# A change to a kernel

A Trainium2 kernel in raw Bass for eight cores. Each change is traced through the code before it is run; then its result is given, and at the end why.

## The inputs

From the reference program:

~~~python
D_MODEL = 1024
BATCH = 2
SEQ = 8192
DEPTH = 1
MEM_LEN = 256
CONV_CH = 512
CONV_WIDTH = 31
N_HEADS = 8
N_KV_HEADS = 2
HEAD_DIM = 64
GQ = N_HEADS // N_KV_HEADS
ATTN_W = N_HEADS * HEAD_DIM
KV_W = N_KV_HEADS * HEAD_DIM
WINDOW = 128
BLOCK = 128
D_MIX = CONV_CH + ATTN_W
D_IN = 2 * CONV_CH + ATTN_W + 2 * KV_W
MEM_HEADS = 4
MEM_HEAD_DIM = D_MODEL // MEM_HEADS
N_GROUPS = 4
EXPERTS_PER_GROUP = 4
N_EXPERTS = N_GROUPS * EXPERTS_PER_GROUP
TOP_K = 2
D_EXPERT = D_MODEL // 2
ALPHA = (2.0 * DEPTH) ** 0.25
BETA = (8.0 * DEPTH) ** -0.25
LN_EPS = 1e-5
kernel_name = 'hybrid_conformer_swa_sink_memory_hmoe'
def setup_inputs(seed: int = 0) -> dict:
    key = jax.random.key(seed)
    ks = jax.random.split(key, 26)
    L = DEPTH
    def nrm(k, shape, scale):
        return jax.random.normal(k, shape, jnp.float32) * scale
    return {
        'x': nrm(ks[0], (BATCH, SEQ, D_MODEL), 1.0),
        'mem': nrm(ks[1], (BATCH, MEM_LEN, D_MODEL), 1.0),
        'w_in': nrm(ks[2], (L, D_MODEL, D_IN), D_MODEL ** -0.5),
        'b_in': nrm(ks[3], (L, D_IN), 0.01),
        'w_dw': nrm(ks[4], (L, CONV_WIDTH, CONV_CH), CONV_WIDTH ** -0.5),
        'b_dw': nrm(ks[5], (L, CONV_CH), 0.01),
        'g_conv_norm': 1.0 + nrm(ks[6], (L, CONV_CH), 0.02),
        'b_conv_norm': nrm(ks[7], (L, CONV_CH), 0.01),
        'attn_sinks': nrm(ks[8], (L, N_HEADS), 0.5),
        'w_out': nrm(ks[9], (L, D_MIX, D_MODEL), BETA * D_MIX ** -0.5),
        'g_ln1': 1.0 + nrm(ks[10], (L, D_MODEL), 0.02),
        'b_ln1': nrm(ks[11], (L, D_MODEL), 0.01),
        'w_mq': nrm(ks[12], (L, D_MODEL, D_MODEL), D_MODEL ** -0.5),
        'w_mkv': nrm(ks[13], (L, D_MODEL, 2 * D_MODEL), D_MODEL ** -0.5),
        'w_mo': nrm(ks[14], (L, D_MODEL, D_MODEL), BETA * D_MODEL ** -0.5),
        'g_ln2': 1.0 + nrm(ks[15], (L, D_MODEL), 0.02),
        'b_ln2': nrm(ks[16], (L, D_MODEL), 0.01),
        'w_group': nrm(ks[17], (L, D_MODEL, N_GROUPS), D_MODEL ** -0.5),
        'b_group': nrm(ks[18], (L, N_GROUPS), 0.01),
        'w_router': nrm(ks[19], (L, N_GROUPS, D_MODEL, EXPERTS_PER_GROUP), D_MODEL ** -0.5),
        'b_router': nrm(ks[20], (L, N_GROUPS, EXPERTS_PER_GROUP), 0.01),
        'w_gate': nrm(ks[21], (L, N_EXPERTS, D_MODEL, D_EXPERT), D_MODEL ** -0.5),
        'w_up': nrm(ks[22], (L, N_EXPERTS, D_MODEL, D_EXPERT), D_MODEL ** -0.5),
        'w_down': nrm(ks[23], (L, N_EXPERTS, D_EXPERT, D_MODEL), BETA * D_EXPERT ** -0.5),
        'g_ln3': 1.0 + nrm(ks[24], (L, D_MODEL), 0.02),
        'b_ln3': nrm(ks[25], (L, D_MODEL), 0.01),
    }
~~~

## The kernel

This version passes the check below. Parts that the changes do not touch are left out, as marked.

~~~python
import numpy as np
from contextlib import ExitStack
import concourse.bass as bass
import concourse.mybir as mybir
from concourse.bass_utils import run_bass_kernel_spmd
F32, BF16 = mybir.dt.float32, mybir.dt.bfloat16
I32, U8, F16 = mybir.dt.int32, mybir.dt.uint8, mybir.dt.float16
ds = bass.ds
AF = mybir.ActivationFunctionType
ALU = mybir.AluOpType
AX = mybir.AxisListType
NCORES = 8
D = 1024
SEQ = 8192
TOK = 2048
NG = 4
GT = 512
HALO = 128
XW = HALO + TOK
# ... lines 20 to 23 left out
NRING = 4
NBLK = 47
EXPB = 24576
class T:
    __slots__ = ("ap", "w", "r", "dsem", "dcnt", "name", "wsame")
    def __init__(self, ap=None, name=""):
        self.ap = ap
        self.w = None
        self.r = {}
        self.dsem = None
        self.dcnt = 0
        self.name = name
# ... lines 36 to 42 left out
class Sched:
    def __init__(self, nc, stack):
# ... lines 45 to 52 left out
        pool = list(self.sem_pool)
# ... lines 54 to 61 left out
    def _collect(self, e, reads, writes):
        deps = {}
        def add(tok, raw):
            if tok is None:
                return
            sem, val = tok
            if sem is e.sem:
                if e.name == "pe":
                    return
            k = sem.name if hasattr(sem, "name") else id(sem)
            k = id(sem)
            if e.observed.get(k, 0) >= val:
                return
            if k not in deps or deps[k][1] < val:
                deps[k] = (sem, val)
        for t in reads:
            add(t.w, True)
        for t in writes:
            add(t.w, False)
            for tok in t.r.values():
                add(tok, False)
        waits = list(deps.values())
        for sem, val in waits:
            e.observed[id(sem)] = val
        return waits
    def op(self, eng, fn, reads=(), writes=(), inc=True, attach=True):
        e = self.engs[eng]
        waits = self._collect(e, reads, writes)
        if inc:
            e.count += 1
            tok = (e.sem, e.count)
        else:
            tok = (e.sem, e.count + 1)
        for t in reads:
            t.r[id(e.sem)] = tok
        for t in writes:
            t.w = tok
            t.r = {}
        esem = e.sem
        can_attach = attach and eng in ("act", "dve", "pool")
        def emit(h):
            ws = list(waits)
            last = ws.pop() if (ws and can_attach) else None
            for sem, val in ws:
                h.wait_ge(sem, val)
            ins = fn(h)
            if last is not None:
                ins._wait_ge(last[0], last[1])
# ... lines 110 to 120 stand in the diff
        st.dcnt += 1
        tok = (st.dsem, 16 * st.dcnt)
        for t in reads:
            t.r[id(st.dsem)] = tok
        for t in writes:
            t.w = tok
            t.r = {}
        if track:
            self.pending_dma[id(st.dsem)] = tok
        dsem = st.dsem
        def emit(h):
            for sem, val in waits:
                h.wait_ge(sem, val)
            fn(h).then_inc(dsem, 16)
        e.ops.append(emit)
    def wait_all_dma(self, eng="sp"):
# ... lines 137 to 143 left out
    def flush(self):
        self.wait_all_dma("sp")
# ... lines 146 to 154 left out
def build_program():
# ... lines 156 to 158 left out
        return dt(name, list(shape), dtype, kind="ExternalInput").ap()
    xT = din("xT", [D, XW])
    xtok = din("xtok", [TOK, D])
    flag = din("flag", [128, 1])
    memT = din("memT", [D, 256])
    w_in = din("w_in", [D, 1792])
    b_in = din("b_in", [128, 14])
    bv_rep = din("bv_rep", [128, 128])
    wdw = din("wdw", [128, 4 * 31])
    cpar = din("cpar", [128, 12])
    sinks = din("sinks", [128, 4])
    w_out = din("w_out", [D, D])
# ... lines 171 to 175 left out
    b_rt = din("b_rt", [128, 20])
    wexp = din("wexp", [16, 128, 12288])
    masks = din("masks", [128, 3 * 512])
    consts = din("consts", [128, 7 * 128])
    identf = din("identf", [128, 128])
    rconst = din("rconst", [128, 640])
    wbf = dt("wbf", [16 * 128 * 12288], BF16, kind="Internal").ap()
# ... lines 183 to 186 left out
    with ExitStack() as stack:
        S = Sched(nc, stack)
        ec = stack.enter_context
        def sb(name, shape, dtype, st=None):
            return (st or stack).enter_context(nc.sbuf_tensor(name, list(shape), dtype))
        banks = []
# ... lines 193 to 196 left out
        def bank():
            b = banks[bstate["i"] % 8]
            bstate["i"] += 1
            return b
        def mm(out_ap, outT_, lhsT, rhs, reads, start, stop):
            S.op("pe", lambda h: h.matmul(out_ap, lhsT=lhsT, rhs=rhs, start=start, stop=stop),
                 reads=reads, writes=[outT_], inc=stop)
        par_b_in = sb("p_b_in", [128, 14], F32)
        par_cpar = sb("p_cpar", [128, 12], F32)
        par_sinks = sb("p_sinks", [128, 4], F32)
        par_flag = sb("p_flag", [128, 1], F32)
        par_bv = sb("p_bv", [128, 128], F32)
        par_wdw = sb("p_wdw", [128, 4 * 31], F32)
        par_brt = sb("p_brt", [128, 20], F32)
        cst = sb("cst", [128, 7 * 128], BF16)
        idf = sb("idf", [128, 128], F32)
        par_t = T(name="params")
        ident_b = cst[:, 0:128]
        ones0 = cst[:, 128:256]
        ones1 = cst[:, 256:384]
        ones512 = cst[:, 384:512]
# ... lines 218 to 231 stand in the diff
             reads=[par_t], writes=[sinkexp_t])
        lg = sb("lg", [128, 16, 20], F32)
# ... lines 234 to 249 stand in the diff
        def layernorm(z_ap, z_t, nch, ones_ap, outs, tmp, ntok=GT, post=None):
            for c in range(nch):
# ... lines 252 to 300 left out
        def ln_tmps(st, pfx, nch):
# ... lines 302 to 307 left out
            tt_ = sb(pfx + "tt", [128, 2, GT], F32, st)
            return (zb, [T() for _ in range(nch)], z2b, [T() for _ in range(nch)], rstd, T(), nmr, nmr_t,
# ... lines 310 to 331 stand in the diff
            qb = sb("qb", [128, 4, GT], BF16, st)
            qb_t = T()
            kA = sb("kA", [128, 128 + GT], BF16, st)
            kB = sb("kB", [128, 128 + GT], BF16, st)
            kh_t, kb_t = T(), T()
            vz = sb("vz", [128, 5, 2, 128], BF16, st)
            vh_t, vb_t = T(), T()
            sg = sb("sg", [128, 2, GT], F32, st)
            sg_t = [T(), T()]
            yc = sb("yc", [128, 4, GT], F32, st)
            yc_t = [T() for _ in range(4)]
            lt = ln_tmps(st, "c", 4)
            pT = sb("pT", [128, 2, 4, GT], BF16, st)
            pT_t = [[T() for _ in range(4)] for _ in range(2)]
            den = sb("den", [128, 2, 2, GT], F32, st)
# ... lines 347 to 354 stand in the diff
            def mem_kv(n):
                w = wkv[n % 2]
                if n < 2:
                    for c in range(4):
                        pb, pb_t = bank()
# ... lines 360 to 365 left out
                else:
                    for mc in range(2):
                        pb, pb_t = bank()
# ... lines 369 to 371 left out
                        S.op("act", lambda h, pb=pb, mc=mc: h.activation(
                            out=vm[:, mc, (n - 2) * 512:(n - 1) * 512], in_=pb[:, :], func=AF.Copy),
                            reads=[pb_t], writes=[vm_t])
            S.op("pool", lambda h: h.memset(kA[:], 0.0), writes=[kh_t, kb_t])
# ... lines 376 to 483 stand in the diff
                              lambda c, gc=gc: ymix[:, c, gc], lambda c, g=g: ymT[c][g])], lt)
                def scores(b):
# ... lines 486 to 488 left out
                    for kv in range(2):
                        kX = kA if kv == 0 else kB
# ... lines 491 to 537 left out
                for b in range(4):
# ... lines 539 to 541 left out
                    pv(b)
                conv_ln()
# ... lines 544 to 559 stand in the diff
                      writes=[wmq_t[q4]], sem_tile=wmq_t[q4])
            for hf in range(2):
# ... lines 562 to 567 stand in the diff
                S.dma("sp", lng[:, i, :], lnrow[:, i * D:(i + 1) * D].to_broadcast([128, D]), writes=[],
                      sem_tile=lng_t)
# ... lines 570 to 580 stand in the diff
            x1T = sb("x1T", [128, 8, GT], BF16, st)
            x1T_t = T()
            qm = sb("qm", [128, 8, GT], BF16, st)
            qm_t = [T() for _ in range(8)]
# ... lines 585 to 587 left out
            rl_t = [T(), T()]
            x2T = sb("x2T", [128, 2, 8, 128], F32, st)
# ... lines 590 to 600 stand in the diff
                    for s_ in reversed(range(ns)):
                        i = step - s_
                        if 0 <= i < n:
                            stages[s_](i)
            def ln_stages(g, gi):
                lb = 2 * gi
                def s_b(q):
                    m = lnst[:, lb + q, :]
                    t_ = lnst_t[lb + q]
# ... lines 610 to 622 left out
                def s_d(q):
                    i = (4 * g + q) % NXT
                    S.op("dve", lambda h: h.tensor_tensor(out=xt[:, i, :], in0=xt[:, i, :], in1=lng[:, gi, :],
                                                          op=ALU.mult),
                         reads=[lng_t, xt_t[i]], writes=[xt_t[i]])
# ... lines 628 to 633 stand in the diff
                i = tt % NXT
                for hf in range(2):
# ... lines 636 to 642 stand in the diff
                m = lnst[:, lb + q, :]
                for hf in range(2):
                    S.op("dve", lambda h, hf=hf: h.bn_stats(out=m[:, 6 * hf:6 * hf + 6],
                                                            in_=xt[:, i, hf * 512:(hf + 1) * 512]),
                         reads=[xt_t[i]], writes=[lnst_t[lb + q]])
                S.op("dve", lambda h: h.bn_aggr(out=m[:, 12:14], in_=m[:, 0:12]), reads=[lnst_t[lb + q]],
                     writes=[lnst_t[lb + q]])
                S.op("dve", lambda h: h.tensor_scalar(m[:, 14:15], m[:, 13:14], EPS, None, op0=ALU.add),
                     reads=[lnst_t[lb + q]], writes=[lnst_t[lb + q]])
            def cast_x(g, q):
                i = (4 * g + q) % NXT
                S.op("act", lambda h: h.activation(out=xbf[:, q % 2, :], in_=xt[:, i, :], func=AF.Copy),
                     reads=[xt_t[i]], writes=[xbf_t[q % 2]])
# ... lines 656 to 662 stand in the diff
                    pv_ = pb[:, :].bitcast(BF16)
                    for k in range(8):
# ... lines 665 to 679 left out
            def s3(g):
# ... lines 681 to 708 left out
                for hd in range(4):
                    if hd + 1 < 4:
                        sc(hd + 1)
# ... lines 712 to 718 stand in the diff
                    cast_x(g, q)
                    S.dma("sp", x2b[tt * 128:(tt + 1) * 128, :], xbf[:, q % 2, :], reads=[xbf_t[q % 2]],
                          writes=[x2b_t[q % 2]], sem_tile=xbf_s[q % 2])
                    S.dma("sp", x2f[tt * 128:(tt + 1) * 128, :], xt[:, i, :], reads=[xt_t[i]],
                          writes=[x2f_t[q]], sem_tile=xt_s[q])
                return s_a, fin
            def router(g):
                for q in range(4):
                    tt = 4 * g + q
# ... lines 728 to 744 left out
                    pb, pb_t = bank()
                    for k in range(8):
                        mm(pb[:, 0:20], pb_t, x2T[:, b2, k, :], wrt[:, k, :], [x2T_t[b2][k // 4], lng_t],
# ... lines 748 to 754 stand in the diff
                              sem_tile=xt_l[tl % NXT])
            def run1(g):
# ... lines 757 to 761 left out
                s_a, fin = s4(g)
                skew(4, [s_a] + ln_stages(g, 2) + [fin])
# ... lines 764 to 771 stand in the diff
                s3(g)
                if g > 0:
                    router(g - 1)
                run4(g)
# ... lines 776 to 781 stand in the diff
            RB = (nc.sbuf_base + 31) // 32 * 32
# ... lines 783 to 791 stand in the diff
                S.dma("sp", lng3[:, i, :], lnrow[:, (4 + i) * D:(5 + i) * D].to_broadcast([128, D]), writes=[],
                      sem_tile=lng3_t)
            lng3_t.w = (lng3_t.dsem, 16 * lng3_t.dcnt)
            i48 = rc[:, 0:48]
            cj = rc[:, 48:52]
            koff = rc[:, 52:76]
# ... lines 798 to 916 left out
            V = sb("V", [1, 1152], F32, st)
# ... lines 918 to 922 left out
            def vop(fn, writes=()):
                S.op("dve", fn, reads=[V_t, Q_t, rc_t], writes=[V_t] + list(writes))
# ... lines 925 to 934 left out
            vop(lambda h: h.tensor_scalar(VI[:, 0:48], VI[:, 0:48], NRING - 1, None, op0=ALU.bitwise_and))
            vop(lambda h: h.tensor_scalar(slf, VI[:, 0:48], float(EXPB), float(RB), op0=ALU.mult, op1=ALU.add))
# ... lines 937 to 942 stand in the diff
                                                 op0=ALU.add, op1=ALU.add), writes=[tab_t])
            vop(lambda h: h.tensor_copy(out=tabL[:, :, 1], in_=slf), writes=[tab_t])
# ... lines 945 to 947 left out
            lregs = [nc.sync.alloc_register(f"l{i}") for i in range(2)]
            loff = bass.RuntimeValue.of_register_unchecked(lregs[0], min_val=0, max_val=15 * 128 * EXPB,
# ... lines 950 to 960 stand in the diff
            def gather_x(b):
                S.dmaf("pool", lambda h: h.indirect_dma_start(
                    out=xg[:, b % 3, :], out_offset=None, in_=x2b[:, :],
                    in_offset=bass.IndirectOffsetOnAxis(ap=idx[:, b:b + 1], axis=0)),
                    reads=[idx_t] + x2b_t, writes=[xg_t[b % 3]], sem_tile=xg_t[b % 3])
            xgT = sb("xgT", [128, 2, 8, 128], BF16, st)
            xgT_t = [T(), T()]
            sgm = sb("sgm", [128, 2, 512], F32, st)
            sgm_t = [T(), T()]
            hx = sb("hx", [128, 2, 512], BF16, st)
# ... lines 971 to 977 left out
            def reg_w(b, lo, hi):
                S.op("pe", lambda h: h.reg_load(pregs[b % 2][lo:hi], tabW[0:1, b, lo:hi]), reads=[tab_t], inc=False)
            def wv(b, k):
                return z8[:, ds(prv[b % 2][k] - RB, 1024)].bitcast(BF16)
            def tx(b):
                pb, pb_t = banks[4]
                pv_ = pb[:, :].bitcast(BF16)
                i = b % 2
                for k in range(8):
                    S.op("pe", lambda h, k=k: h.transpose(out=pv_[:, k * 128:(k + 1) * 128],
                                                          in_=xg[:, b % 3, k * 128:(k + 1) * 128], identity=ident_b),
                         reads=[xg_t[b % 3], cst_t], writes=[pb_t], inc=(k == 7))
# ... lines 990 to 1008 stand in the diff
                pv_ = pb[:, :].bitcast(BF16)
                for k in range(4):
                    S.op("pe", lambda h, k=k: h.transpose(out=pv_[:, k * 128:(k + 1) * 128],
                                                          in_=hx[:, i, k * 128:(k + 1) * 128], identity=ident_b),
                         reads=[hx_t[i], cst_t], writes=[pb_t], inc=(k == 3))
                S.op("dve", lambda h: h.tensor_copy(out=hT[:, i, :], in_=pv_[:, 0:512]),
                     reads=[pb_t], writes=[hT_t[i]])
            def dn(b):
# ... lines 1017 to 1030 left out
                S.dma("sp", Yd[b * 128:(b + 1) * 128, :], yb[:, b % 3, :], reads=yb_t[b % 3], writes=[Y_t[b % 3]],
                      sem_tile=yb_s[b % 3])
            for b in range(NRING):
                load_w(b)
            for b in range(3):
                gather_x(b)
            reg_w(0, 0, 16)
# ... lines 1038 to 1059 stand in the diff
            zf = sb("zf", [128, NF, D], F32, st)
            zf_l = [T() for _ in range(NF)]
# ... lines 1062 to 1075 left out
            def f_a(t):
                i = t % NF
                S.dma("sp", zf[:, i, :], x2f[t * 128:(t + 1) * 128, :], reads=x2f_t, writes=[zf_t[i]],
                      sem_tile=zf_l[i])
                for c in range(2):
                    S.dmaf("pool", lambda h, c=c: h.indirect_dma_start(
                        out=y12[:, c, i, :], out_offset=None, in_=Yd[:, :],
                        in_offset=bass.IndirectOffsetOnAxis(ap=posi[:, 16 * c + t:16 * c + t + 1], axis=0)),
                        reads=[posi_t] + Y_t, writes=[y12_t[c][i]] + wl_t, sem_tile=y12_t[c][i])
# ... lines 1085 to 1117 left out
            def f_d(t):
# ... lines 1119 to 1125 left out
                S.dma("sp", outp[t * 128:(t + 1) * 128, :], zf[:, i, :], reads=[zf_t[i]], writes=[],
                      sem_tile=zf_s[i])
# ... lines 1128 to 1145 left out
    w_in, b_in = f("w_in")[0], f("b_in")[0]
# ... lines 1147 to 1156 left out
        "bv_rep": np.ascontiguousarray(np.tile(b_in_p[1664:1792][None, :], (128, 1))),
# ... lines 1158 to 1165 left out
    wexp = np.empty((16, 128, 12288), np.float32)
# ... lines 1167 to 1172 left out
    shared["sinks"] = np.ascontiguousarray(np.concatenate([np.tile(sk[None, 0:4], (64, 1)),
                                                           np.tile(sk[None, 4:8], (64, 1))], axis=0))
# ... lines 1175 to 1177 left out
    shared["b_rt"] = np.ascontiguousarray(np.tile(br[None, :], (128, 1)))
# ... lines 1179 to 1190 left out
    rconst = np.zeros((128, 640), np.float32)
# ... lines 1192 to 1202 left out
        halo = x[b, s0 - HALO:s0] if s0 > 0 else np.zeros((HALO, D), np.float32)
# ... lines 1204 to 1209 left out
        m["masks"] = np.ascontiguousarray(np.concatenate([np.tile(m_own, (1, 4)), np.tile(m_prev, (1, 4)),
                                                          np.tile(mf, (1, 4))], axis=1))
# ... lines 1212 to 1225 left out
~~~

## The check

Each version is built for the chip and then run in the instruction-level simulator with its race detector on. The run must end, and the outputs must be finite and agree with the reference within bounds. A version can fail by a data race, a semaphore race, a deadlock, NaN or inf, wrong values, a read of memory that it has not written, or a refusal by the build. The simulator fills memory that was never written with NaN and refuses most reads of bytes that still belong to an earlier tile.

## Change 1, to the kernel above

~~~diff
--- before.py
+++ after.py
@@ -110,11 +110,12 @@
             if inc:
                 ins.then_inc(esem, 1)
         e.ops.append(emit)
-    def dma(self, queue, out_ap, in_ap, reads=(), writes=(), sem_tile=None, track=True, **kw):
-        self.dmaf(queue, lambda h: h.dma_start(out=out_ap, in_=in_ap, **kw), reads, writes, sem_tile, track)
-    def dmaf(self, queue, fn, reads=(), writes=(), sem_tile=None, track=True):
+    def dma(self, queue, out_ap, in_ap, reads=(), writes=(), sem_tile=None, track=True, after=(),
+            **kw):
+        self.dmaf(queue, lambda h: h.dma_start(out=out_ap, in_=in_ap, **kw), reads, writes, sem_tile, track, after)
+    def dmaf(self, queue, fn, reads=(), writes=(), sem_tile=None, track=True, after=()):
         e = self.engs[queue]
-        waits = self._collect(e, reads, writes)
+        waits = self._collect(e, list(reads) + list(after), writes)
         st = sem_tile
         if st.dsem is None:
             st.dsem = self.newsem("d")
@@ -218,14 +219,15 @@
         ones1024 = cst[:, 512:640]
         onesP = cst[:, 640:768]
         umat = cst[:, 768:896]
-        plist = [(par_b_in, b_in, "sp"), (par_cpar, cpar, "sp"), (par_sinks, sinks, "sp"),
-                 (par_flag, flag, "sp"), (par_bv, bv_rep, "sp"), (par_wdw, wdw, "sp"), (par_brt, b_rt, "sp"),
-                 (idf, identf, "sp"), (cst, consts, "pool")]
-        cst_t = T(name="consts")
-        for dst, src, q in plist:
-            S.dma(q, dst[:], src, writes=[], sem_tile=(par_t if q == "sp" else cst_t))
-        par_t.w = (par_t.dsem, 16 * par_t.dcnt)
-        cst_t.w = (cst_t.dsem, 16 * cst_t.dcnt)
+        rc = sb("rc", [128, 640], F32)
+        cst_t, dw_t, rc_t = T(name="consts"), T(name="dw"), T(name="rc")
+        plist = [(idf, identf, dw_t), (par_wdw, wdw, dw_t), (par_b_in, b_in, par_t), (par_cpar, cpar, par_t),
+                 (par_sinks, sinks, par_t), (par_flag, flag, par_t), (par_bv, bv_rep, par_t), (par_brt, b_rt, rc_t),
+                 (rc, rconst, rc_t)]
+        for dst, src, t_ in plist:
+            S.dma("sp", dst[:], src, writes=[], sem_tile=t_)
+        for t_ in (par_t, dw_t, rc_t):
+            t_.w = (t_.dsem, 16 * t_.dcnt)
         sinkexp = sb("sinkexp", [128, 4], F32)
         sinkexp_t = T(name="sinkexp")
         S.op("act", lambda h: h.activation(out=sinkexp[:], in_=par_sinks[:], func=AF.Exp),
@@ -234,16 +236,34 @@
         lg_t = T(name="lg")
         x2b_t = [T(), T()]
         x2f_t = [T() for _ in range(4)]
-        wbf_t = T(name="wbf")
-        def stage_w(e):
-            S.dma("pool", wbf[e * 128 * 12288:(e + 1) * 128 * 12288].rearrange("(p f) -> p f", p=128), wexp[e],
-                  writes=[wbf_t], sem_tile=wbf_t, track=False, max_dma_last_dim=8192)
+        wbf_t = [T(name=f"wbf{i}") for i in range(4)]
+        staged = {"n": 0}
+        def stage(n, after=()):
+            for _ in range(n):
+                i = staged["n"]
+                if i == 48:
+                    return
+                staged["n"] = i + 1
+                e, p = i // 3, i % 3
+                t_ = wbf_t[i % 4]
+                S.dma("pool",
+                      wbf[e * 128 * 12288:(e + 1) * 128 * 12288].rearrange("(p f) -> p f", p=128)[
+                          :, p * 4096:(p + 1) * 4096],
+                      wexp[e, :, p * 4096:(p + 1) * 4096], after=after, writes=[], sem_tile=t_, track=False,
+                      max_dma_last_dim=8192)
+                t_.w = (t_.dsem, 16 * t_.dcnt)
         mid = ec(ExitStack())
         ymix = sb("ymix", [128, 8, TOK], BF16, mid)
         ymT = [[T(name=f"ym{c}_{g}") for g in range(NG)] for c in range(8)]
         kmT = sb("kmT", [128, 8, 256], BF16, mid)
         kmT_t = T()
         vm = sb("vm", [128, 2, D], BF16, mid)
+        xb = [sb("xb0", [128, 8, GT], BF16, mid)]
+        wkv = [sb("wkv0", [128, 8, 512], BF16, mid)]
+        xb_t = [T() for _ in range(2)]
+        wkv_t = [T() for _ in range(2)]
+        wout = [wkv[0], xb[0]]
+        wout_t = [wkv_t[0], xb_t[0]]
         vm_t = T()
         def colsl(c):
             return slice(c * 128, (c + 1) * 128)
@@ -310,22 +330,22 @@
                     msq, msq_t, tt_, [T() for _ in range(2)])
         with ExitStack() as st:
             win = sb("win", [128, 8, 1792], BF16, st)
-            win_t = T()
+            win_t = [T() for _ in range(7)]
             msk = sb("msk", [128, 3 * 512], BF16, st)
             msk_t = T()
-            S.dma("pool", msk[:], masks, writes=[msk_t], sem_tile=msk_t)
             mask_own = msk[:, 0:512]
             mask_prev = msk[:, 512:1024]
             mask_first = msk[:, 1024:1536]
-            S.dma("pool", win[:], w_in.rearrange("(c p) m -> p c m", p=128), writes=[win_t], sem_tile=win_t)
             diag = sb("diag", [128, 4 * 31, 128], BF16, st)
-            diag_t = T()
-            S.op("dve", lambda h: h.tensor_tensor(
-                out=diag[:, :, :], in0=idf[:, :].unsqueeze(1).to_broadcast([128, 124, 128]),
-                in1=par_wdw[:, :].unsqueeze(2).to_broadcast([128, 124, 128]), op=ALU.mult),
-                reads=[par_t], writes=[diag_t])
-            xb = [sb(f"xb{i}", [128, 8, GT], BF16, st) for i in range(2)]
-            xb_t = [T() for _ in range(2)]
+            diag_t = [T() for _ in range(4)]
+            def build_diag(j):
+                S.op("dve", lambda h: h.tensor_tensor(
+                    out=diag[:, 31 * j:31 * j + 31, :], in0=idf[:, :].unsqueeze(1).to_broadcast([128, 31, 128]),
+                    in1=par_wdw[:, 31 * j:31 * j + 31].unsqueeze(2).to_broadcast([128, 31, 128]), op=ALU.mult),
+                    reads=[dw_t], writes=[diag_t[j]])
+            xb.append(sb("xb1", [128, 8, GT], BF16, st))
+            xh = sb("xh", [128, 8, HALO], BF16, st)
+            xh_t = T()
             hbuf = sb("hbuf", [128, 4, 32 + GT], BF16, st)
             hh_t = [T() for _ in range(4)]
             hb_t = [T() for _ in range(4)]
@@ -347,8 +367,7 @@
             den_t = [[T(), T()], [T(), T()]]
             memb = sb("memb", [128, 8, 256], BF16, st)
             memb_t = T()
-            wkv = [sb(f"wkv{i}", [128, 8, 512], BF16, st) for i in range(2)]
-            wkv_t = [T(), T()]
+            wkv.append(sb("wkv1", [128, 8, 512], BF16, st))
             def load_kv(n):
                 S.dma("pool", wkv[n % 2][:], w_mkv[:, n * 512:(n + 1) * 512].rearrange("(c p) m -> p c m", p=128),
                       writes=[wkv_t[n % 2]], sem_tile=wkv_t[n % 2])
@@ -376,108 +395,119 @@
             S.op("pool", lambda h: h.memset(kB[:], 0.0), writes=[kh_t, kb_t])
             S.op("pool", lambda h: h.memset(vz[:], 0.0), writes=[vh_t, vb_t])
             S.op("pool", lambda h: h.memset(hbuf[:], 0.0), writes=hh_t + hb_t)
-            def load_x(gi, buf):
-                if gi < 0:
-                    src = xT[:, 0:HALO]
-                    dst = xb[buf][:, :, 0:HALO]
-                else:
-                    src = xT[:, HALO + gi * GT: HALO + (gi + 1) * GT]
-                    dst = xb[buf][:, :, :]
-                S.dma("pool", dst, src.rearrange("(c p) t -> p c t", p=128), writes=[xb_t[buf]],
-                      sem_tile=xb_t[buf])
-            def inproj(col0, buf, nt, pb, pb_t):
+            def load_x(gi):
+                src = xT[:, HALO + gi * GT: HALO + (gi + 1) * GT]
+                S.dma("pool", xb[gi % 2][:, :, :], src.rearrange("(c p) t -> p c t", p=128), writes=[xb_t[gi % 2]],
+                      sem_tile=xb_t[gi % 2])
+            def load_win(n):
+                S.dma("pool", win[:, :, n * 256:(n + 1) * 256],
+                      w_in[:, n * 256:(n + 1) * 256].rearrange("(c p) m -> p c m", p=128), writes=[win_t[n]],
+                      sem_tile=win_t[n])
+            def proj(col0, xs, xs_t, lo, hi, pb, pb_t):
                 for k in range(8):
-                    mm(pb[:, :nt], pb_t, win[:, k, col0:col0 + 128], xb[buf][:, k, :nt],
-                       [win_t, xb_t[buf]], k == 0, k == 7)
-            load_x(-1, 0)
-            for gi in range(-1, NG):
-                buf = (gi + 1) % 2
-                nt = HALO if gi < 0 else GT
-                if gi + 1 < NG:
-                    load_x(gi + 1, (gi + 2) % 2)
-                if gi < 0:
-                    S.dma("pool", memb[:], memT.rearrange("(c p) t -> p c t", p=128), writes=[memb_t],
-                          sem_tile=memb_t)
-                else:
-                    if gi == 0:
-                        load_kv(0)
-                    if gi < 3:
-                        load_kv(gi + 1)
-                    stage_w(2 * gi)
-                    stage_w(2 * gi + 1)
-                hoff = 32 + (GT - nt)
-                koff = 128 + (GT - nt)
-                if gi >= 0:
+                    mm(pb[:, :hi - lo], pb_t, win[:, k, col0:col0 + 128], xs[:, k, lo:hi],
+                       [win_t[col0 // 256], xs_t], k == 0, k == 7)
+            def glu(j, xs, xs_t, lo, hi, c0, dst_t):
+                n = hi - lo
+                pa, pa_t = bank()
+                proj(j * 128, xs, xs_t, lo, hi, pa, pa_t)
+                pg, pg_t = bank()
+                proj((4 + j) * 128, xs, xs_t, lo, hi, pg, pg_t)
+                s = j % 2
+                S.op("act", lambda h: h.activation(
+                    out=sg[:, s, :n], in_=pg[:, :n], func=AF.Sigmoid, bias=par_b_in[:, 4 + j:5 + j]),
+                    reads=[pg_t, par_t], writes=[sg_t[s]])
+                S.op("dve", lambda h: h.scalar_tensor_tensor(
+                    out=hbuf[:, j, c0:c0 + n], in0=pa[:, :n], scalar=par_b_in[:, j:j + 1],
+                    in1=sg[:, s, :n], op0=ALU.add, op1=ALU.mult),
+                    reads=[pa_t, sg_t[s], par_t], writes=[dst_t])
+            def kv(xs, xs_t, nt, koff, slot0, k_t, v_t):
+                pk, pk_t = bank()
+                proj(12 * 128, xs, xs_t, 0, nt, pk, pk_t)
+                for lo, kX in ((0, kA), (64, kB)):
+                    S.op("act", lambda h, lo=lo, kX=kX: h.activation(
+                        out=kX[lo:lo + 64, koff:koff + nt], in_=pk[lo:lo + 64, :nt], func=AF.Identity,
+                        bias=par_b_in[lo:lo + 64, 12:13]),
+                        reads=[pk_t, par_t], writes=[k_t])
+                for b in range(nt // 128):
+                    pv, pv_t = bank()
+                    for k in range(8):
+                        mm(pv[:, 0:128], pv_t, xs[:, k, b * 128:(b + 1) * 128], win[:, k, 13 * 128:14 * 128],
+                           [win_t[6], xs_t], k == 0, k == 7)
+                    for q in range(2):
+                        S.op("dve", lambda h, pv=pv, slot=slot0 + b, q=q: h.tensor_tensor(
+                            out=vz[:, slot, q, 64 * q:64 * q + 64], in0=pv[:, 64 * q:64 * q + 64],
+                            in1=par_bv[:, 64 * q:64 * q + 64], op=ALU.add),
+                            reads=[pv_t, par_t], writes=[v_t])
+            def halo():
+                for j in range(4):
+                    glu(j, xh, xh_t, HALO - 32, HALO, 0, hh_t[j])
+                    S.op("pool", lambda h, j=j: h.tensor_scalar(hbuf[:, j, 0:32], hbuf[:, j, 0:32],
+                                                                par_flag[:, 0:1], None, op0=ALU.mult),
+                         reads=[hh_t[j], par_t], writes=[hh_t[j]])
+                kv(xh, xh_t, 128, 0, 0, kh_t, vh_t)
+            load_x(0)
+            for n in (0, 2, 1, 3, 6):
+                load_win(n)
+            S.dma("pool", xh[:], xT[:, 0:HALO].rearrange("(c p) t -> p c t", p=128), writes=[xh_t], sem_tile=xh_t)
+            for n in (4, 5):
+                load_win(n)
+            S.dma("pool", cst[:], consts, writes=[cst_t], sem_tile=cst_t)
+            S.dma("pool", msk[:], masks, writes=[msk_t], sem_tile=msk_t)
+            build_diag(0)
+            build_diag(1)
+            for gi in range(NG):
+                buf = gi % 2
+                nt = GT
+                if gi > 0:
                     for j in range(4):
-                        if gi == 0:
-                            S.op("pool", lambda h, j=j: h.tensor_scalar(hbuf[:, j, 0:32], hbuf[:, j, GT:GT + 32],
-                                                                        par_flag[:, 0:1], None, op0=ALU.mult),
-                                 reads=[hb_t[j], par_t], writes=[hh_t[j]])
-                        else:
-                            S.op("pool", lambda h, j=j: h.tensor_copy(out=hbuf[:, j, 0:32],
-                                                                      in_=hbuf[:, j, GT:GT + 32]),
-                                 reads=[hb_t[j]], writes=[hh_t[j]])
+                        S.op("pool", lambda h, j=j: h.tensor_copy(out=hbuf[:, j, 0:32], in_=hbuf[:, j, GT:GT + 32]),
+                             reads=[hb_t[j]], writes=[hh_t[j]])
                     S.op("pool", lambda h: h.tensor_copy(out=kA[:, 0:128], in_=kA[:, GT:GT + 128]),
                          reads=[kb_t], writes=[kh_t])
                     S.op("pool", lambda h: h.tensor_copy(out=kB[:, 0:128], in_=kB[:, GT:GT + 128]),
                          reads=[kb_t], writes=[kh_t])
                     S.op("pool", lambda h: h.tensor_copy(out=vz[:, 0, :, :], in_=vz[:, 4, :, :]),
                          reads=[vb_t], writes=[vh_t])
+                if gi + 1 < NG:
+                    load_x(gi + 1)
+                if gi == 0:
+                    S.dma("pool", memb[:], memT.rearrange("(c p) t -> p c t", p=128), writes=[memb_t],
+                          sem_tile=memb_t)
+                    load_kv(0)
+                if gi < 3:
+                    load_kv(gi + 1)
+                else:
+                    for hf in range(2):
+                        S.dma("pool", wout[hf][:], w_out[:, hf * 512:(hf + 1) * 512].rearrange(
+                            "(c p) m -> p c m", p=128), writes=[wout_t[hf]], sem_tile=wout_t[hf])
+                stage(1 if gi == 0 else 2)
                 for j in range(4):
-                    pa, pa_t = bank()
-                    inproj(j * 128, buf, nt, pa, pa_t)
-                    pg, pg_t = bank()
-                    inproj((4 + j) * 128, buf, nt, pg, pg_t)
-                    s = j % 2
-                    S.op("act", lambda h, j=j, s=s, pg=pg, nt=nt: h.activation(
-                        out=sg[:, s, :nt], in_=pg[:, :nt], func=AF.Sigmoid, bias=par_b_in[:, 4 + j:5 + j]),
-                        reads=[pg_t, par_t], writes=[sg_t[s]])
-                    S.op("dve", lambda h, j=j, s=s, pa=pa, nt=nt, hoff=hoff: h.scalar_tensor_tensor(
-                        out=hbuf[:, j, hoff:hoff + nt], in0=pa[:, :nt], scalar=par_b_in[:, j:j + 1],
-                        in1=sg[:, s, :nt], op0=ALU.add, op1=ALU.mult),
-                        reads=[pa_t, sg_t[s], par_t], writes=[hb_t[j]])
-                if gi >= 0:
-                    for j in range(4):
-                        pq, pq_t = bank()
-                        inproj((8 + j) * 128, buf, nt, pq, pq_t)
-                        S.op("act", lambda h, j=j, pq=pq: h.activation(
-                            out=qb[:, j, :], in_=pq[:, :], func=AF.Identity, bias=par_b_in[:, 8 + j:9 + j]),
-                            reads=[pq_t, par_t], writes=[qb_t])
-                pk, pk_t = bank()
-                inproj(12 * 128, buf, nt, pk, pk_t)
-                S.op("act", lambda h, pk=pk, nt=nt, koff=koff: h.activation(
-                    out=kA[0:64, koff:koff + nt], in_=pk[0:64, :nt], func=AF.Identity, bias=par_b_in[0:64, 12:13]),
-                    reads=[pk_t, par_t], writes=[kb_t])
-                S.op("act", lambda h, pk=pk, nt=nt, koff=koff: h.activation(
-                    out=kB[64:128, koff:koff + nt], in_=pk[64:128, :nt], func=AF.Identity,
-                    bias=par_b_in[64:128, 12:13]),
-                    reads=[pk_t, par_t], writes=[kb_t])
-                nblk = nt // 128
-                for b in range(nblk):
-                    slot = 1 + b + (4 - nblk)
-                    pv, pv_t = bank()
-                    for k in range(8):
-                        mm(pv[:, 0:128], pv_t, xb[buf][:, k, b * 128:(b + 1) * 128], win[:, k, 13 * 128:14 * 128],
-                           [win_t, xb_t[buf]], k == 0, k == 7)
-                    S.op("dve", lambda h, pv=pv, slot=slot: h.tensor_tensor(
-                        out=vz[:, slot, 0, 0:64], in0=pv[:, 0:64], in1=par_bv[:, 0:64], op=ALU.add),
-                        reads=[pv_t, par_t], writes=[vb_t])
-                    S.op("dve", lambda h, pv=pv, slot=slot: h.tensor_tensor(
-                        out=vz[:, slot, 1, 64:128], in0=pv[:, 64:128], in1=par_bv[:, 64:128], op=ALU.add),
-                        reads=[pv_t, par_t], writes=[vb_t])
-                if gi < 0:
-                    continue
+                    glu(j, xb[buf], xb_t[buf], 0, GT, 32, hb_t[j])
+                    if gi == 0 and j < 2:
+                        build_diag(2 + j)
+                kv(xb[buf], xb_t[buf], GT, 128, 1, kb_t, vb_t)
+                for j in range(4):
+                    pq, pq_t = bank()
+                    proj((8 + j) * 128, xb[buf], xb_t[buf], 0, GT, pq, pq_t)
+                    S.op("act", lambda h, j=j, pq=pq: h.activation(
+                        out=qb[:, j, :], in_=pq[:, :], func=AF.Identity, bias=par_b_in[:, 8 + j:9 + j]),
+                        reads=[pq_t, par_t], writes=[qb_t])
+                if gi == 0:
+                    halo()
                 g = gi
                 gc = slice(g * GT, (g + 1) * GT)
                 def conv_chunk(j):
                     pc, pc_t = bank()
                     for tap in range(31):
                         mm(pc[:, :], pc_t, diag[:, j * 31 + tap, :], hbuf[:, j, 2 + tap:2 + tap + GT],
-                           [diag_t, hh_t[j], hb_t[j]], tap == 0, tap == 30)
+                           [diag_t[j], hh_t[j], hb_t[j]], tap == 0, tap == 30)
                     S.op("act", lambda h, j=j, pc=pc: h.activation(
                         out=yc[:, j, :], in_=pc[:, :], func=AF.Identity, bias=par_cpar[:, j:j + 1]),
                         reads=[pc_t, par_t], writes=[yc_t[j]])
                     ln_pre(lambda c: yc[:, c, :], lambda c: yc_t[c], j, lt)
+                    if j < 3:
+                        stage(1, [yc_t[j]])
                 def conv_ln():
                     ln_post(lambda c: yc[:, c, :], lambda c: yc_t[c], 4, ones512,
                             [(AF.Silu, lambda c: par_cpar[:, 4 + c:5 + c], lambda c: par_cpar[:, 8 + c:9 + c], [],
@@ -544,16 +574,10 @@
                 mem_kv(gi)
             S.flush()
         with ExitStack() as st:
-            wout = sb("wout", [128, 8, D], BF16, st)
             wmq = sb("wmq", [128, 8, D], BF16, st)
             wmo = sb("wmo", [128, 8, D], BF16, st)
-            wout_t = [T() for _ in range(2)]
             wmq_t = [T() for _ in range(4)]
             wmo_t = [T() for _ in range(2)]
-            for hf in range(2):
-                S.dma("pool", wout[:, :, hf * 512:(hf + 1) * 512],
-                      w_out[:, hf * 512:(hf + 1) * 512].rearrange("(c p) m -> p c m", p=128),
-                      writes=[wout_t[hf]], sem_tile=wout_t[hf])
             for q4 in range(4):
                 S.dma("pool", wmq[:, :, q4 * 256:(q4 + 1) * 256],
                       w_mq[:, q4 * 256:(q4 + 1) * 256].rearrange("(c p) m -> p c m", p=128),
@@ -562,6 +586,17 @@
                 S.dma("pool", wmo[:, :, hf * 512:(hf + 1) * 512],
                       w_mo[:, hf * 512:(hf + 1) * 512].rearrange("(c p) m -> p c m", p=128),
                       writes=[wmo_t[hf]], sem_tile=wmo_t[hf])
+            NXT = 12
+            xt = sb("xt", [128, NXT, D], F32, st)
+            xt_l = [T() for _ in range(NXT)]
+            xt_t = [T() for _ in range(NXT)]
+            xt_s = [T() for _ in range(4)]
+            def load_xt(g):
+                for q in range(4):
+                    tt = 4 * g + q
+                    S.dma("sp", xt[:, tt % NXT, :], xtok[tt * 128:(tt + 1) * 128, :], writes=[xt_t[tt % NXT]],
+                          sem_tile=xt_l[tt % NXT])
+            load_xt(0)
             lng = sb("lng", [128, 4, D], F32, st)
             lng_t = T()
             for i in range(4):
@@ -570,11 +605,8 @@
             wrt = sb("wrt", [128, 8, 20], F32, st)
             S.dma("sp", wrt[:], w_rt.rearrange("p (c n) -> p c n", c=8), writes=[], sem_tile=lng_t)
             lng_t.w = (lng_t.dsem, 16 * lng_t.dcnt)
-            NXT = 12
-            xt = sb("xt", [128, NXT, D], F32, st)
-            xt_l = [T() for _ in range(NXT)]
-            xt_t = [T() for _ in range(NXT)]
-            xt_s = [T() for _ in range(4)]
+            load_xt(1)
+            load_xt(2)
             xbf = sb("xbf", [128, 2, D], BF16, st)
             xbf_t = [T(), T()]
             xbf_s = [T(), T()]
@@ -590,11 +622,6 @@
             x2T_t = [[T(), T()], [T(), T()]]
             lnst = sb("lnst", [128, 8, 20], F32, st)
             lnst_t = [T() for _ in range(8)]
-            for g in range(NG - 1):
-                for q in range(4):
-                    tt = 4 * g + q
-                    S.dma("sp", xt[:, tt % NXT, :], xtok[tt * 128:(tt + 1) * 128, :], writes=[xt_t[tt % NXT]],
-                          sem_tile=xt_l[tt % NXT])
             def skew(n, stages):
                 ns = len(stages)
                 for step in range(n + ns - 1):
@@ -628,6 +655,8 @@
                     S.op("pool", lambda h: h.tensor_tensor(out=xt[:, i, :], in0=xt[:, i, :], in1=lng[:, gi + 1, :],
                                                            op=ALU.add),
                          reads=[lng_t, xt_t[i]], writes=[xt_t[i]])
+                    if g > 0 or gi > 0:
+                        stage(1)
                 return [s_b, s_c, s_d]
             def ln_a(g, q, lb, lhs, wt, wt_t, rd):
                 tt = 4 * g + q
@@ -636,7 +665,7 @@
                     pb, pb_t = bank()
                     hs = slice(hf * 512, (hf + 1) * 512)
                     for k in range(8):
-                        mm(pb[:, :], pb_t, lhs(k), wt[:, k, hs], [wt_t[hf]] + rd(k), k == 0, k == 7)
+                        mm(pb[:, :], pb_t, lhs(k), wt(hf)[:, k, :], [wt_t[hf]] + rd(k), k == 0, k == 7)
                     S.op("dve", lambda h, pb=pb, hs=hs: h.scalar_tensor_tensor(
                         out=xt[:, i, hs], in0=xt[:, i, hs], scalar=ALPHA, in1=pb[:, :], op0=ALU.mult, op1=ALU.add),
                         reads=[pb_t, xt_t[i]], writes=[xt_t[i]])
@@ -656,7 +685,7 @@
             def s1(g):
                 def s_a(q):
                     c0 = (4 * g + q) * 128
-                    ln_a(g, q, 0, lambda k: ymix[:, k, c0:c0 + 128], wout, wout_t, lambda k: [ymT[k][g]])
+                    ln_a(g, q, 0, lambda k: ymix[:, k, c0:c0 + 128], lambda hf: wout[hf], wout_t, lambda k: [ymT[k][g]])
                 def fin(q):
                     cast_x(g, q)
                     pb, pb_t = bank()
@@ -712,7 +741,8 @@
                     pvh(hd)
             def s4(g):
                 def s_a(q):
-                    ln_a(g, q, 4, lambda k: qm[:, k, q * 128:(q + 1) * 128], wmo, wmo_t, lambda k: [qm_t[k]])
+                    ln_a(g, q, 4, lambda k: qm[:, k, q * 128:(q + 1) * 128],
+                         lambda hf: wmo[:, :, hf * 512:(hf + 1) * 512], wmo_t, lambda k: [qm_t[k]])
                 def fin(q):
                     tt = 4 * g + q
                     i = tt % NXT
@@ -748,7 +778,7 @@
                            k == 0, k == 7)
                     S.op("dve", lambda h, pb=pb, tt=tt: h.tensor_tensor(out=lg[:, tt, :], in0=pb[:, 0:20],
                                                                         in1=par_brt[:, :], op=ALU.add),
-                         reads=[pb_t, par_t], writes=[lg_t])
+                         reads=[pb_t, rc_t], writes=[lg_t])
                     if g == 0:
                         tl = 4 * (NG - 1) + q
                         S.dma("sp", xt[:, tl % NXT, :], xtok[tl * 128:(tl + 1) * 128, :], writes=[xt_t[tl % NXT]],
@@ -764,8 +794,6 @@
             run1(0)
             tr1(0)
             for g in range(NG):
-                stage_w(8 + 2 * g)
-                stage_w(9 + 2 * g)
                 if g + 1 < NG:
                     run1(g + 1)
                 s2(g)
@@ -776,6 +804,7 @@
                 if g + 1 < NG:
                     tr1(g + 1)
             router(NG - 1)
+            stage(48)
             S.flush()
         mid.close()
         with ExitStack() as st:
@@ -783,9 +812,11 @@
             ring = sb("ring", [128, NRING, 12288], BF16, st)
             z8 = nc.alloc_sbuf_tensor_at("sb8", [128, NRING * EXPB], U8, offset=RB)
             wl_t = [T() for _ in range(NRING)]
-            rc = sb("rc", [128, 640], F32, st)
-            rc_t = T()
-            S.dma("sp", rc[:], rconst, writes=[rc_t], sem_tile=rc_t)
+            wsrc = wbf.bitcast(U8)
+            for r in range(NRING):
+                S.dma("sp", z8[:, r * EXPB:(r + 1) * EXPB],
+                      wsrc[r * 128 * EXPB:(r + 1) * 128 * EXPB].rearrange("(p f) -> p f", p=128),
+                      reads=wbf_t, writes=[wl_t[r]], sem_tile=wl_t[r])
             lng3 = sb("lng3", [128, 2, D], F32, st)
             lng3_t = T()
             for i in range(2):
@@ -937,6 +968,12 @@
             vop(lambda h: h.tensor_tensor(out=tabW[:], in0=slf.unsqueeze(2).to_broadcast([1, 48, 24]),
                                           in1=koff[0:1, :].unsqueeze(1).to_broadcast([1, 48, 24]), op=ALU.add),
                 writes=[tab_t])
+            vop(lambda h: h.scalar_tensor_tensor(out=of1, in0=rks, scalar=-1.0, in1=Ev, op0=ALU.add,
+                                                 op1=ALU.is_equal))
+            vop(lambda h: h.scalar_tensor_tensor(out=of1, in0=Ev, scalar=float(NRING), in1=of1, op0=ALU.is_lt,
+                                                 op1=ALU.mult))
+            vop(lambda h: h.tensor_tensor(out=of1, in0=chg, in1=of1, op=ALU.mult))
+            vop(lambda h: h.tensor_tensor(out=chg, in0=chg, in1=of1, op=ALU.subtract))
             vop(lambda h: h.scalar_tensor_tensor(out=of1, in0=Ev, scalar=float(128 * EXPB), in1=chg,
                                                  op0=ALU.mult, op1=ALU.mult))
             vop(lambda h: h.scalar_tensor_tensor(out=tabL[:, :, 0], in0=chg, scalar=-1.0, in1=of1,
@@ -950,11 +987,10 @@
                                                            guaranteed_mod_val=0, out_of_modulus=1024)
             ldst = bass.RuntimeValue.of_register_unchecked(lregs[1], min_val=RB, max_val=RB + (NRING - 1) * EXPB,
                                                            guaranteed_mod_val=0, out_of_modulus=32)
-            wsrc = wbf.bitcast(U8)
             def load_w(b):
                 S.op("sp", lambda h: h.reg_load(lregs, tabL[0:1, b, 0:2]), reads=[tab_t], inc=False)
                 S.dma("sp", z8[:, ds(ldst - RB, EXPB)], wsrc[ds(loff, 128 * EXPB)].rearrange("(p f) -> p f", p=128),
-                      reads=[wbf_t], writes=[wl_t[b % NRING]], sem_tile=wl_t[b % NRING],
+                      reads=wbf_t, writes=wl_t if b < NRING else [wl_t[b % NRING]], sem_tile=wl_t[b % NRING],
                       bounds_check="skip_entire_dma")
             xg = sb("xg", [128, 3, D], BF16, st)
             xg_t = [T() for _ in range(3)]
@@ -990,19 +1026,20 @@
                 S.op("act", lambda h: h.activation(out=xgT[:, i, :, :].rearrange("p a b -> p (a b)"), in_=pv_[:, :],
                                                    func=AF.Copy),
                      reads=[pb_t], writes=[xgT_t[i]])
-            def gu(b):
+            def gu(b, half):
                 i = b % 2
-                for half in range(2):
-                    pb, pb_t = banks[2 * i + half]
-                    for k in range(8):
-                        S.op("pe", lambda h, k=k, pb=pb, half=half: h.matmul(
-                            pb[:, :], lhsT=xgT[:, i, k, :], rhs=wv(b, 8 * half + k), start=k == 0, stop=k == 7),
-                            reads=[xgT_t[i], wl_t[b % NRING]], writes=[pb_t], inc=(k == 7))
-                S.op("act", lambda h: h.activation(out=sgm[:, i, :], in_=banks[2 * i][0][:, :], func=AF.Silu),
-                     reads=[banks[2 * i][1]], writes=[sgm_t[i]])
-                S.op("dve", lambda h: h.tensor_tensor(out=hx[:, i, :], in0=sgm[:, i, :], in1=banks[2 * i + 1][0][:, :],
-                                                      op=ALU.mult),
-                     reads=[sgm_t[i], banks[2 * i + 1][1]], writes=[hx_t[i]])
+                pb, pb_t = banks[2 * i + half]
+                for k in range(8):
+                    S.op("pe", lambda h, k=k, pb=pb, half=half: h.matmul(
+                        pb[:, :], lhsT=xgT[:, i, k, :], rhs=wv(b, 8 * half + k), start=k == 0, stop=k == 7),
+                        reads=[xgT_t[i], wl_t[b % NRING]], writes=[pb_t], inc=(k == 7))
+                if half == 0:
+                    S.op("act", lambda h: h.activation(out=sgm[:, i, :], in_=pb[:, :], func=AF.Silu),
+                         reads=[pb_t], writes=[sgm_t[i]])
+                else:
+                    S.op("dve", lambda h: h.tensor_tensor(out=hx[:, i, :], in0=sgm[:, i, :], in1=pb[:, :],
+                                                          op=ALU.mult),
+                         reads=[sgm_t[i], pb_t], writes=[hx_t[i]])
             def ht(b):
                 i = b % 2
                 pb, pb_t = banks[5]
@@ -1038,22 +1075,22 @@
             tx(0)
             for b in range(NBLK + 1):
                 if b < NBLK:
-                    gu(b)
+                    gu(b, 0)
+                if b >= 1:
+                    reg_w(b - 1, 16, 24)
+                    ht(b - 1)
+                if b < NBLK:
+                    gu(b, 1)
                     if b + 1 < NBLK:
                         reg_w(b + 1, 0, 16)
-                if b >= 1:
-                    ht(b - 1)
-                if b >= 1:
-                    reg_w(b - 1, 16, 24)
-                if b + 1 < NBLK:
-                    tx(b + 1)
-                    if b + 3 < NBLK:
-                        gather_x(b + 3)
+                        tx(b + 1)
+                        if b + 3 < NBLK:
+                            gather_x(b + 3)
                 if b >= 1:
                     dn(b - 1)
                     if b - 1 + NRING < NBLK:
                         load_w(b - 1 + NRING)
-            NF = 4
+            NF = 6
             y12 = ring[:, 0:2, :].rearrange("p a b -> p (a b)").bitcast(F32)[:, 0:2 * NF * D].rearrange(
                 "p (c i d) -> p c i d", c=2, i=NF)
             y12_t = [[T() for _ in range(NF)] for _ in range(2)]
~~~

### Trace

1. Hunks in order.
- `dmaf` gains `after`, extra tiles whose writer is awaited.
- Parameter loads split over `dw_t`, `par_t`, `rc_t`; `rc` moves to the outer stack; `cst` load moves later.
- `stage`: 48 pieces of `wbf` over four semaphores `wbf_t[i % 4]`; `xb0`, `wkv0` move to `mid` and double as `wout`.
- `win_t` becomes 7 tokens, `diag_t` 4; new `xh`.
- Phase one is rewritten as `proj`, `glu`, `kv`, `halo`; `wout` loads at `gi == 3`.
- Phase two: `wout` removed, `load_xt` moved, `stage(1)` in `s_d`, `wt(hf)`, router reads `rc_t`, `stage(48)`.
- Phase three: four ring preloads, edits to `chg`, `load_w` writes, `gu` split by half, `NF = 6`.

2. Parameter groups. Each token is set after all its DMAs: `dw_t` 32, `par_t` 80, `rc_t` 32. `build_diag` reads `idf` and `par_wdw` under `dw_t`; the router reads `par_brt` under `rc_t`. Other readers of `idf` are in lines left out. The printed readers are covered.

3. Does a wait on a `wbf_t` semaphore get met by the wrong increments? Pieces 0, 4, ..., 44 share `wbf_t[0]`. `stage` passes `writes=[]` and no reads, so the new piece does not await the earlier one, and the final count is 12 × 16 = 192 per semaphore. The Trainium skill, DMA: Bandwidth & Descriptors, warns that with two DMAs in flight on one semaphore an intermediate count can be filled by the later one. The only printed waits on `wbf_t` are `reads=wbf_t` in phase three, after `stage(48)`, at 192, which needs all twelve complete. Counts: phase one issues 1+2+2+2 = 7 plus 3 × 4 = 12, so 19. Phase two has 32 `s_d` calls less 4 (`g == 0`, `gi == 0`), so 28, giving 47. `stage(48)` issues piece 47 and returns at `i == 48`. Pieces cover 3 × 4096 = 12288 disjoint columns. No partial wait exists.

4. `win` chunks. `col0 // 256`: values j = 0..3 give chunks 0,0,1,1; gates 512..896 give 2,2,3,3; q 1024..1408 give 4,4,5,5; k 1536 gives 6; v columns 1664:1792 name `win_t[6]`. Chunks 0,2,1,3,6,4,5 are all loaded, 7 × 256 = 1792. Every read has its loader.

5. `halo`. `glu(j, xh, xh_t, 96, 128, 0, hh_t[j])` writes `hbuf[:, j, 0:32]` from the last 32 halo tokens, the same tokens the old code copied from `GT:GT + 32`. The pool multiply reads and writes `hh_t[j]`, so it waits on the DVE write and `conv_chunk` waits on it. `kv(xh, xh_t, 128, 0, 0, kh_t, vh_t)` fills `kA/kB[:, 0:128]` and slot 0; the unused halves are zero from the memsets, which write both tokens. Main `kv` fills 128:640 and slots 1..4. For `gi > 0` the copies read `hb_t`, `kb_t`, `vb_t` before the group overwrites them. Inside `kv` the local `pv` shadows nothing used there, and the later `for kv in range(2)` is local to `scores`.

6. `xb` rotation and the `wout` alias. `load_x(gi + 1)` writes `xb[(gi+1) % 2]` and waits on its readers through `xb_t`. At `gi == 3` compute uses `xb[1]`; `wout[1] = xb[0]` was last read in group 2, and the load writes `xb_t[0]`. `wout[0] = wkv[0]` was last read by `mem_kv(2)`; `mem_kv(3)` uses `wkv[1]`. `load_kv(gi + 1)` overwrites the buffer of `mem_kv(gi - 1)`, already issued. Shapes are [128, 8, 512], matching `wt(hf)[:, k, :]`. Both live in `mid` until after phase two. `wout_t` holds the same token objects, so `ln_a` waits on the right DMA.

7. Space. Phase one gains `xh` (2048 B) and `rc` (2560 B) per partition; the rest moves between stacks. The total cannot be formed from the printed lines. Phase two loses 16 KiB of `wout`, keeps 16 KiB in `mid`, and gains `rc`. Phase three adds 2 × 4096 B to `zf`; `y12` needs 2 × 6 × 1024 = 12288 floats, and two ring slots hold 24576 bf16 = 12288 floats, an exact fit. `RB` is computed from `nc.sbuf_base` at that point, so it follows `rc`.

8. `load_xt`. Groups 0..2 fill slots 0..11 with one semaphore each; the `lng_t` token is set after its five DMAs. `load_xt(1)` and `load_xt(2)` use `xt_l`, not `lng_t`, so its count is untouched.

9. Preloads and `load_w`. Slot r receives expert r, `wl_t[r].w` = (sem r, 16). `load_w(0)` writes all four tokens, so SP waits for all four preloads, then every `wl_t[r].w` = (sem 0, 32). `load_w(1)` waits on that and sets (sem 1, 32), and so on to (sem 3, 32). `gu(0, 0)` reads `wl_t[0]` and waits (sem 3, 32), which follows the whole chain. Each semaphore has one DMA in flight at a time. Later loads keep the old single-token form. A skipped DMA under `skip_entire_dma` occurs in the old form too; its increment behaviour is not printed, and the Trainium skill does not say.

10. Is a needed load dropped? The new lines form `of1 = chg × (Ev < 4) × (rks − 1 == Ev)` and subtract it from `chg`, turning `tabL[:, :, 0]` to −1 there. With 0/1 values the result stays 0/1. A load is dropped only for experts 0..3 whose rank minus one equals the expert number, the case where slot `rank − 1` holds that expert from the preload. The definitions of `rks`, `Ev` and the source of `VI` are left out. With 4096 assignments over 16 experts, experts 0..3 are almost surely all present and take slots 0..3; no earlier load targets those slots, since expert 4 reuses slot 0 only afterwards. `of1` is overwritten by the following line before use in `tabL`, and `vop` chains each op on `V_t`. `tabW` is built before `chg` changes.

11. Reordered expert loop, registers. Trip b: `gu(b,0)` uses registers 0:8 of set b%2; `reg_w(b-1,16,24)` loads set (b−1)%2; `gu(b,1)` uses 8:16; `reg_w(b+1,0,16)` overwrites 0:16 of set (b−1)%2, last used by `gu(b-1,1)` in the previous trip; `dn(b-1)` uses 16:24. At b = 0, `reg_w(0,0,16)` and `tx(0)` precede. At b = 46 no `tx(47)`; b = 47 runs only `reg_w(46, 16, 24)`, `ht(46)`, `dn(46)`. The ranges never collide.

12. Same loop, tiles. `ht(b-1)` reads `hx_t` written in `gu(b-1,1)`. The DVE multiply reads `sgm_t[i]` from half 0 and its own bank `2i+1`; Silu reads bank `2i`. Each group has `start=k == 0` in its own bank. `tx(b+1)` writes `xgT[(b+1) % 2]` after its readers. `gather_x(b+3)` overwrites slot b%3, read by `tx(b)` earlier, under `xg_t`. All are token-ordered.

13. Weighing. No printed line gives a certain fault. Open items rest on unseen lines: readers of `idf`, the meaning of `rks`, the space totals, the skew depth behind `NF`. The riskiest new access is `gu` reading preloaded ring slots, closed by `writes=wl_t if b < NRING`. Next is the shared `wbf_t` semaphores, closed by `reads=wbf_t` at 192. The forecast is a pass.

Verdict before the run: it passes the check (chance of passing: 66 in 100).

### Result

The version passed the check. It also gave the right result on a Trainium2 chip.

## Why change 1 passed

A near version read memory that it had not written, or went out of bounds:

~~~text
RuntimeError: Attempt to read data for sbuf tensor sb8_4999 (id: 57) accessed memory that's potentially conflicting with
  - ring (line 192, 
~~~

From that version to this one:

~~~diff
--- before.py
+++ after.py
@@ -815,5 +815,6 @@
             wsrc = wbf.bitcast(U8)
             for r in range(NRING):
-                S.dma("sp", ring[:, r, :], wbf[r * 128 * 12288:(r + 1) * 128 * 12288].rearrange("(p f) -> p f", p=128),
+                S.dma("sp", z8[:, r * EXPB:(r + 1) * EXPB],
+                      wsrc[r * 128 * EXPB:(r + 1) * 128 * EXPB].rearrange("(p f) -> p f", p=128),
                       reads=wbf_t, writes=[wl_t[r]], sem_tile=wl_t[r])
             lng3 = sb("lng3", [128, 2, D], F32, st)
~~~

The most fragile place is the new ring preload in phase three. Two tensors cover the same bytes: `ring`, and `z8`, allocated as "sb8" at `offset=RB`. The expert matmuls that are printed read weights through `wv`, which returns `z8[:, ds(prv[b % 2][k] - RB, 1024)]`.

In the kernel before the change, `load_w` wrote every slot through `z8[:, ds(ldst - RB, EXPB)]`, so those bytes belonged to "sb8" before the first read. After the change, the edit to `chg` drops the loads of preloaded experts, and the preload becomes the only writer of those slots before their first read. The line that keeps it right is its destination, `z8[:, r * EXPB:(r + 1) * EXPB]`, with 24576 bytes equal to 12288 bf16.

The near version wrote `ring[:, r, :]`. Its message reports a read of `sb8_4999` conflicting with `ring`. The instruction is not named; it is likely the first `gu` matmul.

The rule comes from the check and the message: most reads under one tensor name of SBUF bytes last written under another are refused. Both forms are ordered by `wl_t` and likely address the same bytes, so the near fault is likely the simulator's alone; a chip run of that version is not shown.

The trace in hindsight. The forecast held, but the trace missed the risk the near version exposes. Step 13 picked the right access, and step 9 closed its ordering correctly: each `wl_t[r]` semaphore goes 16, then 32. It never asked under which name the slots are written, `z8` or `ring`, which decided the case. The counts of steps 3 and 7 hold on recount: 19 + 28 + 1 = 48 pieces, 192 per semaphore, 12288 floats for `y12`. Steps 2, 7, 9 and 10 rested on left-out lines or a guess: readers of `idf`, space totals, skipped-DMA increments, the meaning of `rks`. The pass settles these doubts, and the depth behind `NF`, for these inputs.

To carry over. When a change adds a write into SBUF that two tensors alias (here `ring` and one from `alloc_sbuf_tensor_at`) and drops the load that wrote it before, check that the new write uses the same tensor name as the later reads, besides checking the waits.
